# A change to a kernel

A Trainium2 kernel in raw Bass. Each change is traced through the code before it is run; then its result is given, and at the end why.

## The inputs

From the reference program:

~~~python
D_MODEL = 1024
BATCH = 1
SEQ = 256
DEPTH = 2
GRID_W = 64
CTX_LEN = 256
NA_HEAD_DIM = 64
NA_HEADS = (D_MODEL // 2) // NA_HEAD_DIM
NA_WIDTH = NA_HEADS * NA_HEAD_DIM
NA_KH = 8
NA_KW = 16
ML_HEAD_DIM = 128
ML_HEADS = (D_MODEL // 2) // ML_HEAD_DIM
ML_WIDTH = ML_HEADS * ML_HEAD_DIM
ML_CHUNK = 128
ML_GATE_CAP = 15.0
AB_IN_WIDTH = 3 * NA_WIDTH + 4 * ML_WIDTH + 4 * ML_HEADS
RW_HEAD_DIM = 64
RW_HEADS = D_MODEL // RW_HEAD_DIM
RW_DECAY_LORA = 64
RW_AAA_LORA = 64
RW_GATE_LORA = 160
RW_GN_EPS = 64e-5
D_FF = 4 * D_MODEL
ROPE_BASE = 10000.0
NORM_EPS = 1e-6
DEPTH_2 = 1
CHUNK = 64
CONV_K = 4
GDN_HEADS = D_MODEL // 128
GDN_DK = 128
GDN_DV = 128
GDN_QK = GDN_HEADS * GDN_DK
GDN_V = GDN_HEADS * GDN_DV
GDN_CONV_CH = 2 * GDN_QK + GDN_V
SSD_P = 64
SSD_HEADS = D_MODEL // SSD_P
SSD_G = 2
SSD_N = 128
SSD_INNER = SSD_HEADS * SSD_P
SSD_BC = SSD_G * SSD_N
SSD_CONV_CH = SSD_INNER + 2 * SSD_BC
MIX_WIDTH = GDN_V + SSD_INNER
N_EXPERTS = 32
TOP_K = 4
D_FF_2 = D_MODEL
def setup_inputs(seed=0):
    out = dict(first_inputs(seed))
    for name, value in second_inputs(seed + 1).items():
        if name != "x":
            out[name + "_2"] = value
    return out
def setup_inputs(seed=0):
    import zlib
    import numpy as np
    out = dict(_drawn_inputs(seed))
    spreads = {}
    factors = {'na_q_norm': 8.0,
     'na_k_norm': 8.0,
     'na_rpb': 8.0,
     'ml_head_norm': 3.933,
     'rw_w1': 8.0,
     'rw_w2': 8.0,
     'rw_a0': 3.806,
     'rw_lnx_w': 3.173,
     'rw_lnx_b': 6.42,
     'norm2_g_2': 3.041,
     'ssd_d_2': 8.0}
    for name, (base, spread) in spreads.items():
        noise = np.random.default_rng([zlib.crc32(name.encode()), seed]).standard_normal(out[name].shape)
        drawn = base * np.exp(spread * noise) if base else spread * noise
        out[name] = jnp.asarray(drawn.astype(out[name].dtype))
    for name, factor in factors.items():
        out[name] = (out[name] * factor).astype(out[name].dtype)
    return out
~~~

## The kernel

This version passes the check below. Parts that the changes do not touch are left out, as marked.

~~~python
import math
from contextlib import ExitStack
import numpy as np
import concourse.bass as bass
from concourse import mybir
F32 = mybir.dt.float32
U32 = mybir.dt.uint32
I32 = mybir.dt.int32
BF16 = mybir.dt.bfloat16
F32R = mybir.dt.float32r
ALU = mybir.AluOpType
ACT = mybir.ActivationFunctionType
AX = mybir.AxisListType
P = 128
D = 1024
# ... lines 16 to 21 left out
SLOTS = 3
SLOT = KT * 512
NA_H, NA_D = 8, 64
# ... lines 25 to 28 left out
RW_H, RW_D = 16, 64
# ... lines 30 to 36 left out
N_EXP, TOP_K = 32, 4
SWI_ALPHA, SWI_LIMIT = 1.702, 7.0
LEVELS = 7
# ... lines 40 to 60 left out
CH = 64
C2_ID, C2_LOS, C2_UPS, C2_LO, C2_UP = range(5)
C2_LVL = 5
HALF_LEVELS = LEVELS - 1
# ... lines 65 to 69 left out
    for level in range(HALF_LEVELS):
# ... lines 71 to 121 left out
    def link(self, ins):
        self.mark(ins)
        self.wait()
# ... lines 125 to 127 left out
class Ring:
    def __init__(self, nc):
        self.nc = nc
        self.buf = nc.alloc_sbuf_tensor("ring", [P, SLOTS, SLOT], F32)
        self.rounded = rounded_alias(nc, self.buf)
        self.loaded = [nc.alloc_semaphore(f"ring_loaded_{i}") for i in range(SLOTS)]
        self.gemm_done = nc.alloc_semaphore("gemm_done")
        self.plan, self.after = [], []
# ... lines 136 to 155 left out
    def take(self, pe):
        i = self.used
        pe.wait_ge(self.loaded[i % SLOTS], 16 * (i // SLOTS + 1))
        self.used += 1
        return self.view(i)
# ... lines 161 to 176 left out
def rep(ap, n, at=1):
    x = ap.unsqueeze(at)
    shape = list(x.shape)
    shape[at] = n
    return x.to_broadcast(shape)
# ... lines 182 to 206 left out
    def take(self, pe, k):
        pe.wait_ge(self.s_low, k + 1)
        return self.parts(k)
# ... lines 210 to 229 left out
        banks = ph.ps("bank", [P, 8, 512])
# ... lines 231 to 303 left out
        self.row = ph.sb("mod_row", [P, 2, 512])
# ... lines 305 to 317 left out
    def copy(self, act, n):
        act.wait_ge(self.ring.gemm_done, self.done0 + n + 1)
        if n >= 2:
            act.wait_ge(self.s_mod, n - 1)
        self.g.nc.scalar.copy(self.row[:, n % 2, :], self.pr[:, n % 2, :]).then_inc(self.s_row, 1)
# ... lines 323 to 419 left out
def norm_T(g, name, tiles, dst, scale, shift, gain=None, off=0, fetch=None, modulate=None, lead=2, tokens=None):
# ... lines 421 to 513 left out
def turn(g, name, jobs, after=None):
# ... lines 515 to 562 left out
        banks = ph.ps("bank", [P, 8, 512])
# ... lines 564 to 664 left out
def ab_prepare(g, pa, pb, rows, rope, gates, bm, win, rpb_cols, window, const, modulate):
    nc, ring = g.nc, g.ring
    with Phase(g, "abprep") as ph:
# ... lines 668 to 672 left out
        s_ms, s_rt, s_g, s_t = ph.sem("mean"), ph.sem("root"), ph.sem("gates"), ph.sem("tanh")
# ... lines 674 to 770 left out
def attention(g, proj, qT, kT, catT, bm):
    nc = g.nc
    scale = NA_D ** -0.5
    KINDS = ((2,), (3,), (0, 1))
    units = [(p, q) for p in range(NA_H // 2) for q in range(3)]
    N = len(units)
    with Phase(g, "attn") as ph:
# ... lines 778 to 781 left out
        S = ph.ps("scores", [P, 3, 2, 512])
        O = ph.ps("outT", [P, 2, 512])
        s_s, s_mx, s_e, s_r, s_dg, s_t = (ph.sem(n) for n in ("scores", "max", "exp", "inverse_sum", "diagonal", "turned"))
# ... lines 785 to 791 left out
        with nc.Block() as block:
            @block.vector
            def _(dve):
                ch = Chain(dve, own)
                v = nc.vector
                def top(u):
# ... lines 798 to 800 left out
                    if q < 2:
                        lat = S[:, u % 3, :, 256:512]
# ... lines 803 to 842 left out
            def _(act):
                def exps(u):
                    p, q = units[u]
                    act.wait_ge(s_mx, u + 1)
                    if u >= 2:
                        act.wait_ge(s_t, u - 1)
                    w = 512 // len(KINDS[q])
                    for a in range(2):
                        for k in range(len(KINDS[q])):
                            j = a * len(KINDS[q]) + k
                            sl = slice(w * k, w * k + w)
                            ins = nc.scalar.activation(pr[:, u % 2, a, sl], S[:, u % 3, a, sl], ACT.Exp,
                                                       bias=st[:, u % 3, 1, j:j + 1], scale=scale,
                                                       accum_out=st[:, u % 3, 2, j:j + 1])
                    ins.then_inc(s_e, 1)
# ... lines 858 to 966 left out
def mlstm(g, proj, qT, kT, rowo, colg, sel, head_row, hs, back):
# ... lines 968 to 981 left out
    with Phase(g, "mlstm") as ph:
# ... lines 983 to 1003 left out
        with nc.Block() as block:
            @block.vector
            def _(dve):
# ... lines 1007 to 1012 left out
                def diagonal(u):
# ... lines 1014 to 1017 left out
                    for s in range(TT):
                        ins = v.tensor_scalar(w_of(u, s, slice(s * P, s * P + P)), gb[:, d, s * P:(s + 1) * P], colg[:, s, 2 * d, h:h + 1], 0.0,
                                              ALU.add, ALU.min)
                    ins.then_inc(s_dg, 1)
                def product(u):
# ... lines 1023 to 1025 left out
                    for s in range(TT):
                        dve.wait_ge(s_raw, TT * h + (s + 1 if s < 2 else TT))
                        for cols in runs(used[d][s]):
                            w = w_of(u, s, cols)
                            ins = v.tensor_tensor(w, raw_of(s, cols), w, ALU.mult)
                    ins.then_inc(s_w, 1)
# ... lines 1032 to 1074 left out
            def _(act):
# ... lines 1076 to 1080 left out
                def exps(u):
                    h, d = units[u]
                    act.wait_ge(s_dg, u + 1)
                    nc.scalar.activation(diag_of(u), diag_of(u), ACT.Exp).then_inc(s_dx, 1)
                    for s in range(TT):
                        for cols in runs([t for t in used[d][s] if t != s]):
                            ins = nc.scalar.activation(w_of(u, s, cols), gb[:, d, cols], ACT.Exp,
                                                       bias=colg[:, s, 2 * d, h:h + 1])
                    ins.then_inc(s_x, 1)
# ... lines 1090 to 1192 left out
def rw_project(g, mu, krow, lw, bias_rows, scr, low_w, low_a, sg0, sg1, b16, pick, s_st, stage):
# ... lines 1194 to 1197 left out
    N = len(units)
    chunk_end = [sum((u[0], u[1]) <= (p, c) for u in units) for p in range(3) for c in range(2)]
    KK_UNITS = 2 * TT
    with Phase(g, "rwproj") as ph:
# ... lines 1202 to 1212 left out
        banks = ph.ps("bank", [P, BANKS, 512])
# ... lines 1214 to 1227 left out
        with nc.Block() as block:
# ... lines 1229 to 1353 left out
            def _(dve):
                ch = Chain(dve, own)
                v = nc.vector
                def mix(m):
                    p, t = mixes[m]
                    col = PROJ[p][1]
                    for kt in range(KT):
                        ins = v.scalar_tensor_tensor(out=xs[:, kt, tok(t)], in0=xx[:, kt, tok(t)], scalar=mu[:, col, kt:kt + 1],
                                                     in1=g.xT[:, kt, tok(t)], op0=ALU.mult, op1=ALU.add)
                    ins.then_inc(s_mix, 1)
# ... lines 1364 to 1368 left out
                def sums(u):
                    dve.wait_ge(s_sq, u + 1)
                    v.tensor_reduce(ss[:, 0, 8 * u:8 * u + 8], heads8(sq[:, 0:512]), AX.X, ALU.add).then_inc(s_ss, 1)
# ... lines 1372 to 1427 left out
DECAY = math.exp(-0.5)
def rw_chunks(g, scr, low_w, low_a, w2, a2, ctab, b16, pick, rows, y, coef, tables, s_stored):
    nc = g.nc
    M8 = KT
    with Phase(g, "rwkv") as ph:
        ldk = ph.sb("loaded", [P, 3, D])
        K_, KK_, R_ = range(3)
        vs = [g.x[:, b, :] for b in range(2)]
        at = [ph.sb(f"A{b}", [P, D]) for b in range(2)]
        bt = [ph.sb(f"B{b}", [P, D]) for b in range(2)]
        kt_ = [ph.sb(f"K{b}", [P, D]) for b in range(2)]
        rt = g.tmp
        tr = g.xT[:, :, :].rearrange("p a b -> p (a b)").rearrange("p (q a b) -> p q a b", q=4, a=M8)
        st = [ph.sb(f"state{b}", [P, M8, CH]) for b in range(3)]
        pc = [ph.sb(f"chunk_decay{b}", [P, M8, 2]) for b in range(2)]
        L, X, Y, T, Lo, MT, RB, RK = ([ph.sb(f"{n}{l}", [P, M8, CH]) for l in range(2)]
                                      for n in ("L", "X", "Y", "T", "Lo", "mat_KA", "mat_BR", "mat_KR"))
        banks = [ph.ps(f"lane{l}", [P, 4, 512]) for l in range(2)]
        n = lambda x: ph.sem(x)
        two = lambda x: [ph.sem(f"{x}{l}") for l in range(2)]
        s_ldk, s_ldv, s_til = n("k_loaded"), n("v_loaded"), n("tilde")
        s_wl, s_al, s_tot, s_cum = n("w_logits"), n("a_logits"), n("totals"), n("cum")
        s_sw, s_sa, s_pc, s_ei, s_at, s_ea = n("w"), n("a"), n("chunk_decay"), n("exp_in"), n("cum_before"), n("exp_a")
        s_tr, s_trd, s_tra = n("turned"), n("turned_by_v"), n("turned_by_a")
        s_pl, s_pm, s_prb, s_prk = two("prod_L"), two("prod_M"), two("prod_RB"), two("prod_RK")
        s_x0, s_l, s_m, s_rb, s_rk, s_mask = two("X0"), two("L"), two("M"), two("RB"), two("RK"), n("masked")
        s_lo, s_t, s_tc, s_yr, s_yc, s_xr, s_xc = (two("level"), two("T"), two("T_copied"), two("Y_ready"),
                                                  two("Y_copied"), two("X_ready"), two("X_copied"))
        s_mv, s_mvc, s_w, s_wc, s_u, s_uc = two("MV"), two("MV_copied"), two("W"), two("W_copied"), two("U"), two("U_copied")
        s_pt, s_ptc, s_g, s_gc, s_qt, s_qtc = two("PT"), two("PT_copied"), two("G"), two("G_copied"), two("QT"), two("QT_copied")
        s_ch, s_s, s_y0, s_y, s_yo, own = n("chain"), n("state"), two("y_local"), two("y"), two("y_out"), n("v_chain")
        steps = [(0, t) for t in (0, 1, 2, 3)] + [(1, t) for t in (1, 0, 3, 2)]
        N = len(steps)
        lat = lambda i: steps[i][1] >= 2
        last_of_dir = lambda i: i % 4 == 3
        order = lambda i: (0, 1) if steps[i][0] == 0 else (1, 0)
        cs = lambda c: slice(CH * c, CH * c + CH)
        lanes = lambda tile: tile.rearrange("p (m l c) -> p m l c", l=2, c=CH)
        small = lambda b: ctab[:, b * CH:(b + 1) * CH]
        wide = lambda b: ctab[:, N_SMALL * CH + b * P:N_SMALL * CH + (b + 1) * P]
        chunk_of = ctab[:, N_SMALL * CH + 2 * P:N_SMALL * CH + 2 * P + 2]
# ... lines 1469 to 1478 stand in the diff
            def _(sync):
                for i, (d, t) in enumerate(steps):
                    if i:
                        sync.wait_ge(s_til, i)
                    for q, name in enumerate(("k", "kk", "r")):
                        if i == 0:
                            continue
                        if name == "r" and not lat(i):
# ... lines 1487 to 1490 left out
                        sync.dma_start(ldk[:, q, :], scr[name][t - (2 if name == "r" else 0)]).then_inc(s_ldk, 16)
                    if i >= 2:
                        sync.wait_ge(s_g[1], i - 1)
                    if i >= 2 and lat(i - 2):
                        sync.wait_ge(s_y0[1], sum(lat(j) for j in range(i - 1)))
# ... lines 1496 to 1500 left out
            def _(pool):
# ... lines 1502 to 1504 left out
                for i, (d, t) in enumerate(steps):
                    masks = [(m, l) for m in (RB, RK) for l in range(2)] if lat(i) else []
                    incl = small(C2_UP if d == 0 else C2_LO)
                    for k in range(1, HALF_LEVELS):
                        for l in range(2):
                            take(s_l[l] if k == 1 else s_t[l])
                            v.tensor_tensor(Lo[l][:, :, :], L[l][:, :, :],
                                            rep(small(C2_LVL + HALF_LEVELS * d + k), M8), ALU.mult).then_inc(s_lo[l], 1)
# ... lines 1513 to 1519 left out
            def _(pe):
# ... lines 1521 to 1555 left out
                def products(i):
                    A, B, K, R = range(4)
                    jobs = ((A, B, 0, s_pl), (K, A, 3, s_pm), (B, R, 1, s_prb), (K, R, 2, s_prk))
                    for lhs, rh, q, s in jobs[:4 if lat(i) else 2]:
                        for m in range(M8):
                            for l, c in QUADS:
                                mm = nc.tensor.matmul(banks[l][cs(c), q, m * CH:m * CH + CH], tr[cs(l), lhs, m, cs(c)],
                                                      tr[cs(l), rh, m, cs(c)], start=True, stop=True)
                                if m == M8 - 1 and c != l:
                                    mm.then_inc(s[l], 1)
                def first_level(i, l):
                    take(s_x0[l])
                    take(s_l[l])
                    if lat(i):
                        take(s_rb[l])
# ... lines 1571 to 1605 stand in the diff
                        for c in range(2):
                            mm = nc.tensor.matmul(banks[l][cs(c), 3, m * CH:m * CH + CH], MT[l][cs(c), m, :],
                                                  lanes(vs[i % 2])[cs(c), m, l, :], start=True, stop=True)
                    mm.then_inc(s_mv[l], 1)
                def solve(i, l):
# ... lines 1611 to 1623 stand in the diff
                    b, k, v = (lanes(x) for x in (bt[i % 2][:, :], kt_[i % 2][:, :], vs[i % 2]))
                    w = lanes(at[i % 2][:, :])
                    for l in range(2):
                        take(s_wc[l])
                    for m in range(M8):
                        for c, l in QUADS:
                            mm = nc.tensor.matmul(banks[c][cs(l), 1, m * CH:m * CH + CH], w[cs(c), m, l, :], b[cs(c), m, l, :],
# ... lines 1631 to 1704 left out
                for i in range(N):
                    nxt = i + 1 < N
# ... lines 1707 to 1748 left out
                        turn_in(i + 1, q)
                    if nxt:
                        turned(i + 1, nq - 2, nq)
                    if lat(i):
                        for l in range(2):
                            take(s_yo[l])
# ... lines 1755 to 1761 stand in the diff
                        take(s)
                        nc.scalar.activation(dst[i % 2][:, j * 512:j * 512 + 512], banks[j][:, 3, :], ACT.Sigmoid).then_inc(done, 1)
                def decay(i):
                    take(s_tot)
                    nc.scalar.activation(pc[i % 2][:, :, :], banks[0][:, 3, 0:16].rearrange("p (a b) -> p a b", b=2),
                                         ACT.Exp, scale=-DECAY).then_inc(s_pc, 1)
                def exps(i):
# ... lines 1769 to 1780 stand in the diff
                        nc.scalar.copy(tr[:, q, 4:8, :], banks[1][:, (3, 0)[q % 2], :].rearrange("p (a b) -> p a b", a=4))\
                            .then_inc(s_tra, 1)
                def copy(dst, src, ready, done):
                    take(ready)
                    nc.scalar.copy(dst, heads(src)).then_inc(done, 1)
                for name in ("w2", "a2", "masks"):
                    tables[name].issue(act)
                act.dma_start(ldk[:, K_, :], scr["k"][steps[0][1]]).then_inc(s_ldk, 16)
                act.dma_start(ldk[:, KK_, :], scr["kk"][steps[0][1]]).then_inc(s_ldk, 16)
# ... lines 1790 to 1795 left out
                exps(0)
                exp_a(0)
                turned(0, 0, 4 if lat(0) else 3)
                for i in range(N):
                    nxt = i + 1 < N
                    if lat(i):
                        for l in range(2):
                            copy(RB[l][:, :, :], banks[l][:, 1, :], s_prb[l], s_rb[l])
# ... lines 1804 to 1830 stand in the diff
                        copy(lanes(at[i % 2][:, :])[:, :, l, :], banks[l][:, 0, :], s_w[l], s_wc[l])
                    for c in range(2):
                        copy(T[c][:, :, :], banks[c][:, 3, :], s_g[c], s_gc[c])
                    if nxt:
                        turned(i + 1, 0, 4 if lat(i + 1) else 3)
            @block.vector
            def _(dve):
                ch, take = Chain(dve, own), Take(dve)
                v = nc.vector
                def mix_k(i):
                    k = kt_[i % 2][:, :]
                    take(s_sa, 2)
                    take(s_ldk, 16 * (3 if lat(i) else 2))
                    if i == 0:
                        tables["ka"].wait(dve)
                        tables["masks"].wait(dve)
                    ch.link(v.scalar_tensor_tensor(out=k, in0=bt[i % 2][:, :], scalar=-1.0, in1=rows["ka"],
# ... lines 1848 to 1859 stand in the diff
                    for j in range(2):
                        take(s_ei, 2 if lat(i) else 1)
                        sl = slice(j * 512, j * 512 + 512)
                        ch.mark(v.tensor_tensor(at[i % 2][:, sl], banks[j][:, 3, :], at[i % 2][:, sl], ALU.subtract))
                    ch.wait()
                    v.sem_inc(s_at, 1)
                def scale(i):
                    e_a, e_i, e_r = (tr[:, q, :, :].rearrange("p a b -> p (a b)") for q in range(3))
                    a, b, k = at[i % 2][:, :], bt[i % 2][:, :], kt_[i % 2][:, :]
                    ch.mark(v.tensor_tensor(b, b, e_i, ALU.mult))
                    ch.mark(v.tensor_tensor(k, k, e_i, ALU.mult))
                    if lat(i):
                        ch.mark(v.tensor_tensor(rt[:, :], ldk[:, R_, :], e_r, ALU.mult))
                    take(s_ea)
                    ch.mark(v.scalar_tensor_tensor(out=a, in0=e_a, scalar=-1.0, in1=ldk[:, KK_, :], op0=ALU.mult, op1=ALU.mult))
                    ch.wait()
                    v.sem_inc(s_til, 1)
                def turned(i, first, last):
                    for q in range(first, last):
                        take(s_tr, 2)
                        v.tensor_copy(tr[:, q, 0:4, :], banks[0][:, (3, 0)[q % 2], :].rearrange("p (a b) -> p a b", a=4))\
                            .then_inc(s_trd, 1)
                def chain(i, j):
                    c = order(i)[j]
                    new = st[(2 * i + j + 1) % 3][:, :, :]
                    take(s_ch)
                    take(s_gc[c])
# ... lines 1887 to 1894 stand in the diff
                for i, (d, t) in enumerate(steps):
                    nxt = i + 1 < N
                    if i % 4 == 0:
                        v.memset(st[(2 * i) % 3][:, :, :], 0.0).then_inc(s_s, 1)
                    strict_lo, strict_up = (C2_LOS, C2_UPS) if d == 0 else (C2_UPS, C2_LOS)
                    level0 = small(C2_LVL + HALF_LEVELS * d)
                    for l in range(2):
                        take(s_pl[l])
                        ch.link(v.tensor_tensor(Lo[l][:, :, :], heads(banks[l][:, 0, :]), rep(level0, M8), ALU.mult))
                        v.tensor_tensor(T[l][:, :, :], Lo[l][:, :, :], rep(small(C2_ID), M8), ALU.add).then_inc(s_x0[l], 1)
                        take(s_x0[l])
                        v.tensor_tensor(L[l][:, :, :], heads(banks[l][:, 0, :]), rep(small(strict_lo), M8), ALU.mult)\
                            .then_inc(s_l[l], 1)
                    for l in range(2):
# ... lines 1909 to 1937 stand in the diff
                    for c in order(i):
# ... lines 1939 to 1944 stand in the diff
                            v.tensor_tensor(Lo[c][:, :, :], heads(banks[c][:, 0, :]), tr[:, 3, :, cs(c)], ALU.add)\
                                .then_inc(s_qtc[c], 1)
                    chain(i, 0)
                    if nxt:
                        turned(i + 1, 0, 1)
# ... lines 1950 to 1964 left out
def rw_readout(g, y, coef, v, rows, sg0, sg1, g2a, g2b, out, modulate):
    nc = g.nc
    with Phase(g, "rwread") as ph:
# ... lines 1968 to 1972 left out
        with nc.Block() as block:
# ... lines 1974 to 1996 left out
            def _(dve):
                ch = Chain(dve, own)
                m.zero(dve)
                heads = lambda a: a.rearrange("p (h d) -> p h d", h=RW_H)
# ... lines 2001 to 2012 left out
                for t in range(2):
# ... lines 2014 to 2022 left out
                    for j in range(2):
                        dve.wait_ge(s_mm, 2 * t + j + 1)
                        sl = slice(j * 512, j * 512 + 512)
# ... lines 2026 to 2028 left out
def gd_conv(g, feat, taps, bias, x_high, x_low):
# ... lines 2030 to 2033 left out
    with Phase(g, "gdconv") as ph:
# ... lines 2035 to 2040 left out
        banks = ph.ps("bank", [P, 5, 512])
# ... lines 2042 to 2054 left out
        with nc.Block() as block:
# ... lines 2056 to 2135 left out
            def _(dve):
                ch = Chain(dve, own)
                def scale(n):
                    dve.wait_ge(s_sp, n + 1)
                    if n == 0:
                        dve.wait_ge(s_out, NH)
                    v = feat[:, 2 * n:2 * n + 2, :]
                    nc.vector.scalar_tensor_tensor(out=v, in0=v, scalar=P ** -0.5 if 2 * n < GD_H else 1.0,
                                                   in1=spread[:, n % 2, :].rearrange("p (a b) -> p a b", a=2),
                                                   op0=ALU.mult, op1=ALU.mult).then_inc(s_unit, 1)
                for k in range(DEPTH):
                    weights.low(dve, k)
                for f in range(F):
# ... lines 2149 to 2153 left out
                    for j in range(1, 4):
                        ins = nc.vector.scalar_tensor_tensor(out=a, in0=pad[:, f % 4, j:j + 256],
# ... lines 2156 to 2159 left out
                        else:
                            ins.then_inc(s_acc, 1)
# ... lines 2162 to 2174 left out
def gd_gates(g, p2, rows, beta, dt, ga, cums):
    nc = g.nc
    with Phase(g, "gdgates") as ph:
# ... lines 2178 to 2182 left out
        with nc.Block() as block:
# ... lines 2184 to 2204 left out
            def _(act):
                act.wait_ge(s_z, 1)
                nc.scalar.activation(az[:, :, :], az[:, :, :], ACT.Exp, scale=-1.0).then_inc(s_a, 1)
# ... lines 2208 to 2210 left out
                nc.scalar.activation(ea[:, :], rows[:, 24:48], ACT.Exp).then_inc(s_a, 1)
# ... lines 2212 to 2220 left out
def gd_chunks(g, feat, ktok, vtok, beta, ga, cums, og, table):
    nc = g.nc
    with Phase(g, "gdn") as ph:
        M8 = GD_H
# ... lines 2225 to 2230 left out
        L, X, Y, T, Lo = ([ph.sb(f"{n}{i}", [P, M8, CH]) for i in range(2)] for n in ("L", "X", "Y", "T", "Lo"))
        us = [ph.sb(f"U{l}", [P, 4, P]) for l in range(2)]
        st = [g.tmp[:, 512 * l:512 * l + 512].rearrange("p (h c) -> p h c", h=4) for l in range(2)]
        ex = ph.sb("exps", [P, 3, 2, 8])
# ... lines 2235 to 2240 left out
        banks = [ph.ps(f"lane{l}", [P, 4, 512]) for l in range(2)]
        own, s_c, s_ce = ph.sem("chain"), ph.sem("cols"), ph.sem("cols_exp")
        two = lambda x: [ph.sem(f"{x}{l}") for l in range(2)]
        s_wide, s_gb, s_dif, s_pos, s_expL, s_neg, s_expT = (two(x) for x in ("wide", "gb", "dif", "pos", "expL", "neg", "expT"))
        s_row, s_mL, s_mT, s_L, s_M, s_rhs = (two(x) for x in ("rowmask", "decL", "decT", "L", "M", "rhs"))
        s_l0, s_x0, s_lo, s_t, s_tc, s_yr, s_yc, s_xr, s_xc = (two(x) for x in (
            "L0", "X0", "level", "T", "T_copied", "Y_ready", "Y_copied", "X_ready", "X_copied"))
        s_join, s_joinc, s_off, s_full, s_zero = two("join"), two("join_copied"), two("off"), two("full"), ph.sem("zeroed")
# ... lines 2249 to 2251 left out
        cs = lambda c: slice(CH * c, CH * c + CH)
        other = lambda m, c: cs(c if m % 2 == 0 else 1 - c)
        place = lambda m: 4 * (1 - m % 2) + m // 2
        T_of = lambda i, m: T[i][:, 4 * (m % 2) + m // 2, :]
        Y_of = lambda i, m: Y[i][:, place(m), :]
        t_bank = lambda i, m: banks[i][:, m % 2, 64 * (m // 2):64 * (m // 2) + 64]
        y_bank = lambda i, m: banks[i][:, 1 - m % 2, 256 + 64 * (m // 2):320 + 64 * (m // 2)]
        pair = lambda tile: tile.rearrange("p (q a) c -> p q (a c)", q=2)
        cells = [(i, l) for i in range(2) for l in range(2)]
        with nc.Block() as block:
# ... lines 2262 to 2266 left out
            def _(dve):
# ... lines 2268 to 2293 left out
                def start(i):
                    for l in range(2):
                        take(s_L[l])
                    v.tensor_tensor(Lo[i][:, :, :], L[i][:, :, :], rep(levels[:, 0, :], M8), ALU.mult).then_inc(s_l0[i], 1)
                    take(s_l0[i])
                    v.tensor_tensor(T[i][:, :, :], Lo[i][:, :, :], rep(ident[:, :], M8), ALU.add).then_inc(s_x0[i], 1)
# ... lines 2300 to 2329 left out
                for k in range(HALF_LEVELS):
                    for i in range(2):
                        take(s_yr[i])
                        if k:
                            v.tensor_tensor(pair(Y[i][:, :, :]), banks[i][:, 0:2, 256:512], pair(Y[i][:, :, :]), ALU.add)\
                                .then_inc(s_yc[i], 1)
                        else:
                            take(s_xc[i])
                            take.n[s_xc[i].name] += HALF_LEVELS - 1
                            v.tensor_copy(pair(Y[i][:, :, :]), banks[i][:, 0:2, 256:512]).then_inc(s_yc[i], 1)
                for i in range(2):
                    take(s_yc[i], HALF_LEVELS)
                    for c in range(2):
                        v.tensor_copy(Yf[i][cs(c), :, cs(c)], Y[i][cs(c), :, :]).then_inc(s_full[i], 1)
                for i in range(2):
                    take(s_off[i])
                    v.tensor_copy(Yf[i][cs(0), :, cs(1)].rearrange("p (q a) c -> p q a c", q=2),
                                  banks[i][cs(0), 0:2, 256:512].rearrange("p q (a c) -> p q a c", c=CH)).then_inc(s_full[i], 1)
# ... lines 2348 to 2371 left out
            def _(pool):
# ... lines 2373 to 2393 left out
                for k in range(1, HALF_LEVELS):
                    for i in range(2):
                        take(s_yr[i] if k == 1 else s_t[i])
                        v.tensor_tensor(Lo[i][:, :, :], L[i][:, :, :], rep(levels[:, k, :], M8), ALU.mult).then_inc(s_lo[i], 1)
            @block.scalar
            def _(act):
                take = Take(act)
                def decays(i, l):
# ... lines 2402 to 2406 left out
                    nc.scalar.activation(decL[l], decL[l], ACT.Exp, scale=-1.0).then_inc(s_expL[l], 1)
                    nc.scalar.activation(decT[i][l], dif[l], ACT.Relu, scale=-1.0).then_inc(s_neg[l], 1)
                    take(s_neg[l])
                    nc.scalar.activation(decT[i][l], decT[i][l], ACT.Exp, scale=-1.0).then_inc(s_expT[l], 1)
                take(s_c, 2)
                nc.scalar.activation(ex[:, 0, :, :], cums[:, 0:2, 0:8], ACT.Exp).then_inc(s_ce, 1)
                nc.scalar.activation(ex[:, 1, :, :], ex[:, 1, :, :], ACT.Exp).then_inc(s_ce, 1)
                for i, l in cells:
                    decays(i, l)
                for i in range(2):
                    take(s_yr[i])
                    for q in range(2):
                        ins = nc.scalar.copy(X[i][:, :, :].rearrange("p (a q) c -> p a q c", q=2)[:, :, q, :],
                                             banks[i][:, 1 + q, 0:256].rearrange("p (a c) -> p a c", c=CH))
                    ins.then_inc(s_xc[i], 1)
                for k in range(1, HALF_LEVELS):
                    for i in range(2):
                        take(s_t[i])
                        nc.scalar.copy(pair(T[i][:, :, :]), banks[i][:, 0:2, 0:256]).then_inc(s_tc[i], 1)
                    for i in range(2):
                        take(s_xr[i])
                        nc.scalar.copy(X[i][:, :, :], banks[i][:, 2, :].rearrange("p (m c) -> p m c", m=M8)).then_inc(s_xc[i], 1)
                for i in range(2):
                    take(s_join[i])
                    for q in range(2):
                        nc.scalar.copy(T[i][cs(q), 4 * q:4 * q + 4, :],
                                       banks[i][cs(q), q, 0:256].rearrange("p (a c) -> p a c", c=CH)).then_inc(s_joinc[i], 1)
# ... lines 2434 to 2734 left out
        banks = ph.ps("bank", [P, 4, 512])
# ... lines 2736 to 2762 left out
def router(g, rw, rb, iota, bdown, acc, rank, topg, XgT, table, S, gsel):
    nc = g.nc
    with Phase(g, "router") as ph:
# ... lines 2766 to 2782 left out
        two = ph.sb("over_two_items", [N_EXP, P])
# ... lines 2784 to 2786 left out
        pt = ph.ps("small", [P, 2, 512])
        pb = ph.ps("wide", [P, 4, 512])
        s_ld, s_l, s_t, s_e, s_g, s_gt, s_gc, s_b, own = (ph.sem(x) for x in (
# ... lines 2790 to 2953 left out
def experts(g, w_gu, w_down, b_gu, XgT, table, y_dram):
    nc, ring = g.nc, g.ring
    base = ring.used
    U, V, C = GU_UNITS, DN_UNITS, 256
    assert SLOTS == 3 and ring.issued == base + SLOTS
    with Phase(g, "experts") as ph:
# ... lines 2960 to 2974 left out
        s_t, s_tc, s_y, s_st, s_end = (ph.sem(x) for x in ("turned", "turned_copied", "y", "stored", "end"))
        def unit(u):
            if u < 2 * SLOTS:
                flat = ring.buf[:, (base + u // 2) % SLOTS, (u % 2) * 2048:(u % 2) * 2048 + 2048]
            elif u < U:
                flat = g.xT[:, :, :].rearrange("p a b -> p (a b)")[:, (u - 6) * 2048:(u - 5) * 2048]
# ... lines 2981 to 3228 left out
def layer0(g, a, ident, const, x_in):
# ... lines 3230 to 3232 left out
    with ExitStack() as outer:
        osb = lambda n, s, dt=F32: outer.enter_context(nc.sbuf_tensor(n, s, dt))
        pb = osb("projB", [P, TT, 2064])
        gates = osb("gates", [P, TT, 16])
        small = osb("small", [P, 16 + 64 + 64])
# ... lines 3238 to 3278 left out
    with ExitStack() as outer:
        osb = lambda n, s, dt=F32: outer.enter_context(nc.sbuf_tensor(n, s, dt))
# ... lines 3281 to 3287 left out
def layer1(g, a):
# ... lines 3289 to 3292 left out
    with ExitStack() as outer:
        osb = lambda n, s, dt=F32: outer.enter_context(nc.sbuf_tensor(n, s, dt))
# ... lines 3295 to 3349 left out
def block2(g, a, out):
    nc = g.nc
    mod = lambda j, t: g.mods[0][:, 8 * j:8 * j + 8, 0]
    with ExitStack() as outer:
        osb = lambda n, s, dt=F32: outer.enter_context(nc.sbuf_tensor(n, s, dt))
        gains = osb("gains", [P, 2, KT])
        with ExitStack() as mid:
            msb = lambda n, s, dt=F32: mid.enter_context(nc.sbuf_tensor(n, s, dt))
# ... lines 3358 to 3420 left out
def program(nc, a, out, parts=(0, 1, 2), x_out=None):
# ... lines 3422 to 3425 left out
    g.xT = nc.alloc_sbuf_tensor("xT", [P, KT, 512], F32)
    g.xT_low = rounded_alias(nc, g.xT)
    g.tmp = nc.alloc_sbuf_tensor("tmp", [P, D], F32)
# ... lines 3429 to 3524 left out
~~~

## The check

Each version is built for the chip and then run in the instruction-level simulator with its race detector on. The run must end, and the outputs must be finite and agree with the reference within bounds. A version can fail by a data race, a semaphore race, a deadlock, NaN or inf, wrong values, a read of memory that it has not written, or a refusal by the build. The simulator fills memory that was never written with NaN and refuses most reads of bytes that still belong to an earlier tile.

## Change 1, to the kernel above

~~~diff
--- before.py
+++ after.py
@@ -1469,10 +1469,22 @@
         heads = lambda ap: ap.rearrange("p (m c) -> p m c", m=M8)
         QUADS = ((0, 0), (1, 1), (0, 1), (1, 0))
         other = lambda m, c: cs(c if m % 2 == 0 else 1 - c)
-        T_of = lambda l, m: T[l][:, 4 * (m % 2) + m // 2, :]
-        Y_of = lambda l, m: Y[l][:, 4 * (1 - m % 2) + m // 2, :]
-        t_bank = lambda l, m: banks[l][:, m % 2, 64 * (m // 2):64 * (m // 2) + 64]
-        y_bank = lambda l, m: banks[l][:, 1 - m % 2, 256 + 64 * (m // 2):320 + 64 * (m // 2)]
+        odd = lambda k, m: m % 2 if k % 2 else (m // 2) % 2
+        nth = lambda k, m: m // 2 if k % 2 else 2 * (m // 4) + m % 2
+        cross = lambda k, m: odd(k, m) ^ odd(k + 1, m) if k else m % 2
+        at_level = lambda k, m, c: cs(c ^ odd(k, m))
+        T_of = lambda k, l, m: T[l][:, 4 * odd(k, m) + nth(k, m), :]
+        Y_of = lambda k, l, m: Y[l][:, 4 * (1 - odd(k, m)) + nth(k, m), :]
+        X_of = lambda k, l, m: X[l][:, 4 * (1 - cross(k - 1, m)) + m // 2, :]
+        flat = lambda l: banks[l][:, :, :].rearrange("p a b -> p (a b)")
+        t_bank = lambda k, l, m: flat(l)[:, 512 * odd(k, m) + 64 * nth(k, m):512 * odd(k, m) + 64 * nth(k, m) + 64]
+        y_at = lambda k, m: 256 + 512 * (2 - odd(k, m)) + 64 * nth(k, m)
+        y_bank = lambda k, l, m: flat(l)[:, y_at(k, m):y_at(k, m) + 64]
+        x_at = lambda k, m: 256 + 768 * (1 - cross(k, m)) + 64 * (m // 2)
+        x_bank = lambda k, l, m: flat(l)[:, x_at(k, m):x_at(k, m) + 64]
+        x_both = lambda l: flat(l)[:, 256:1792].rearrange("p (q s) -> p q s", q=2)[:, :, 0:256]
+        quarters = lambda tile: tile.rearrange("p (q a) c -> p q a c", q=2)
+        in_turn = lambda f: [m for two in zip([m for m in range(M8) if not f(m)], [m for m in range(M8) if f(m)]) for m in two]
         pair = lambda tile: tile.rearrange("p (q a) c -> p q (a c)", q=2)
         with nc.Block() as block:
             @block.sync
@@ -1571,35 +1583,36 @@
                         take(s_rk[l])
                     for m in range(M8):
                         for c in range(2):
-                            mm = nc.tensor.matmul(y_bank(l, m)[cs(c), :], T[l][cs(c), m, :], small(C2_ID)[cs(c), :],
+                            mm = nc.tensor.matmul(y_bank(0, l, m)[cs(c), :], T[l][cs(c), m, :], small(C2_ID)[cs(c), :],
                                                   start=True, stop=True)
                     for q in range(2):
                         for c in range(2):
                             z = T[l][cs(c), :, :].rearrange("p (a q) c -> p a q c", q=2)[:, :, q, :]
-                            mm = nc.tensor.matmul(banks[l][other(q, c), 1 + q, 0:256], small(C2_ID)[cs(c), :], z,
+                            mm = nc.tensor.matmul(x_both(l)[cs(c ^ q), 1 - q, :], small(C2_ID)[cs(c), :], z,
                                                   start=True, stop=True)
                     mm.then_inc(s_yr[l], 1)
                 def level_t(k, l):
                     take(s_lo[l])
                     take(s_yc[l])
-                    for m in range(M8):
+                    for m in in_turn(lambda m: odd(k, m)):
                         for c in range(2):
-                            mm = nc.tensor.matmul(t_bank(l, m)[other(m, c), :], Lo[l][cs(c), m, :],
-                                                  Y_of(l, m)[cs(c), :], start=True, stop=True)
+                            mm = nc.tensor.matmul(t_bank(k, l, m)[at_level(k, m, c), :], Lo[l][cs(c), m, :],
+                                                  Y_of(k - 1, l, m)[cs(c), :], start=True, stop=True)
                     mm.then_inc(s_t[l], 1)
                 def level_yx(k, l):
                     take(s_tc[l])
                     take(s_xc[l])
-                    for m in range(M8):
-                        for c in range(2):
-                            mm = nc.tensor.matmul(y_bank(l, m)[cs(c), :], X[l][other(m, c), m, :],
-                                                  T_of(l, m)[other(m, c), :], start=True, stop=True)
+                    for m in in_turn(lambda m: odd(k, m)):
+                        for row in range(2):
+                            c = row ^ odd(k, m)
+                            mm = nc.tensor.matmul(y_bank(k, l, m)[cs(c), :], X_of(k, l, m)[cs(row), :],
+                                                  T_of(k, l, m)[cs(row), :], start=True, stop=True)
                     mm.then_inc(s_yr[l], 1)
                     if k < HALF_LEVELS - 1:
-                        for m in range(M8):
-                            for c in range(2):
-                                mm = nc.tensor.matmul(banks[l][other(m, c), 2, m * CH:m * CH + CH], T_of(l, m)[other(m, c), :],
-                                                      X[l][other(m, c), m, :], start=True, stop=True)
+                        for m in in_turn(lambda m: cross(k, m)):
+                            for row in range(2):
+                                mm = nc.tensor.matmul(x_bank(k, l, m)[cs(row ^ cross(k, m)), :], T_of(k, l, m)[cs(row), :],
+                                                      X_of(k, l, m)[cs(row), :], start=True, stop=True)
                         mm.then_inc(s_xr[l], 1)
                 def mask_times_v(i, l):
                     for m in range(M8):
@@ -1611,13 +1624,13 @@
                     take(s_yc[l])
                     for m in range(M8):
                         for c in range(2):
-                            mm = nc.tensor.matmul(banks[l][cs(c), 0, m * CH:m * CH + CH], Y_of(l, m)[cs(c), :],
+                            mm = nc.tensor.matmul(banks[l][cs(c), 0, m * CH:m * CH + CH], Y_of(HALF_LEVELS - 1, l, m)[cs(c), :],
                                                   lanes(at[i % 2][:, :])[cs(c), m, l, :], start=True, stop=True)
                     mm.then_inc(s_w[l], 1)
                     take(s_mvc[l])
                     for m in range(M8):
                         for c in range(2):
-                            mm = nc.tensor.matmul(banks[l][cs(c), 2, m * CH:m * CH + CH], Y_of(l, m)[cs(c), :],
+                            mm = nc.tensor.matmul(banks[l][cs(c), 2, m * CH:m * CH + CH], Y_of(HALF_LEVELS - 1, l, m)[cs(c), :],
                                                   L[l][cs(c), m, :], start=True, stop=True)
                     mm.then_inc(s_u[l], 1)
                 def carry(i):
@@ -1755,7 +1768,7 @@
             @block.scalar
             def _(act):
                 take = Take(act)
-                flat = lambda q: tr[:, q, :, :].rearrange("p a b -> p (a b)")
+                exp_of = lambda q: tr[:, q, :, :].rearrange("p a b -> p (a b)")
                 def sigmoid(i, which):
                     dst, s, done = ((at, s_wl, s_sw), (bt, s_al, s_sa))[which]
                     for j in range(2):
@@ -1769,12 +1782,12 @@
                     for j in range(2):
                         take(s_cum)
                         sl = slice(j * 512, j * 512 + 512)
-                        nc.scalar.activation(flat(1)[:, sl], banks[j][:, 3, :], ACT.Exp, scale=DECAY).then_inc(s_ei, 1)
+                        nc.scalar.activation(exp_of(1)[:, sl], banks[j][:, 3, :], ACT.Exp, scale=DECAY).then_inc(s_ei, 1)
                         if lat(i):
-                            nc.scalar.activation(flat(2)[:, sl], banks[j][:, 3, :], ACT.Exp, scale=-DECAY).then_inc(s_ei, 1)
+                            nc.scalar.activation(exp_of(2)[:, sl], banks[j][:, 3, :], ACT.Exp, scale=-DECAY).then_inc(s_ei, 1)
                 def exp_a(i):
                     take(s_at)
-                    nc.scalar.activation(flat(0), at[i % 2][:, :], ACT.Exp, scale=-DECAY).then_inc(s_ea, 1)
+                    nc.scalar.activation(exp_of(0), at[i % 2][:, :], ACT.Exp, scale=-DECAY).then_inc(s_ea, 1)
                 def turned(i, first, last):
                     for q in range(first, last):
                         take(s_tr, 2)
@@ -1804,27 +1817,25 @@
                             copy(RK[l][:, :, :], banks[l][:, 2, :], s_prk[l], s_rk[l])
                     for l in range(2):
                         take(s_yr[l])
-                        for q in range(2):
-                            ins = nc.scalar.copy(X[l][:, :, :].rearrange("p (a q) c -> p a q c", q=2)[:, :, q, :],
-                                                 banks[l][:, 1 + q, 0:256].rearrange("p (a c) -> p a c", c=CH))
-                        ins.then_inc(s_xc[l], 1)
-                        take.n[s_yr[l].name] += HALF_LEVELS - 1
+                        nc.scalar.copy(pair(X[l][:, :, :]), x_both(l)).then_inc(s_xc[l], 1)
                     if nxt:
                         sigmoid(i + 1, 0)
                     for k in range(1, HALF_LEVELS):
-                        for l in range(2):
-                            take(s_t[l])
-                            nc.scalar.copy(pair(T[l][:, :, :]), banks[l][:, 0:2, 0:256]).then_inc(s_tc[l], 1)
                         if nxt:
                             if k == 1:
                                 sigmoid(i + 1, 1)
-                            if k == 3:
-                                exps(i + 1)
-                        if nxt:
                             if k == 2:
                                 decay(i + 1)
                             if k == 3:
+                                exps(i + 1)
+                            if k == 4:
                                 exp_a(i + 1)
+                        for l in range(2):
+                            take(s_yr[l])
+                            nc.scalar.copy(pair(Y[l][:, :, :]), banks[l][:, 1:3, 256:512]).then_inc(s_yc[l], 1)
+                            if k < HALF_LEVELS - 1:
+                                take(s_xr[l])
+                                nc.scalar.copy(pair(X[l][:, :, :]), x_both(l)).then_inc(s_xc[l], 1)
                     for l in range(2):
                         copy(L[l][:, :, :], banks[l][:, 3, :], s_mv[l], s_mvc[l])
                     for l in range(2):
@@ -1848,12 +1859,14 @@
                                                    op0=ALU.add, op1=ALU.mult))
                     ch.link(v.scalar_tensor_tensor(out=k, in0=k, scalar=1.0, in1=ldk[:, K_, :],
                                                    op0=ALU.add, op1=ALU.mult))
+                def mix_b(i):
                     ch.link(v.tensor_tensor(bt[i % 2][:, :], bt[i % 2][:, :], ldk[:, KK_, :], ALU.mult))
+                def bonus_first(i):
+                    ch.link(v.tensor_tensor(rt[:, :], ldk[:, R_, :], kt_[i % 2][:, :], ALU.mult))
                 def bonus(i):
                     d, t = steps[i]
                     if i == 2:
                         tables["rk"].wait(dve)
-                    ch.link(v.tensor_tensor(rt[:, :], ldk[:, R_, :], kt_[i % 2][:, :], ALU.mult))
                     ch.link(v.tensor_tensor(rt[:, :], rt[:, :], rows["rk"], ALU.mult))
                     ch.link(v.tensor_reduce(coef[:, d, t - 2, :], rt[:, :].rearrange("p (h d) -> p h d", h=RW_H), AX.X, ALU.add))
                 def before(i):
@@ -1887,8 +1900,7 @@
                     ch.link(v.tensor_tensor(new, heads(banks[c][:, 1, :]), T[c][:, :, :], ALU.add))
                     v.tensor_tensor(new, new, rep(pc[i % 2][:, :, c], CH, 2), ALU.mult).then_inc(s_s, 1)
                 mix_k(0)
-                if lat(0):
-                    bonus(0)
+                mix_b(0)
                 before(0)
                 scale(0)
                 turned(0, 0, 4 if lat(0) else 3)
@@ -1909,29 +1921,27 @@
                         take(s_pm[l])
                         v.tensor_tensor(MT[l][:, :, :], heads(banks[l][:, 3, :]), rep(small(strict_up), M8), ALU.mult)\
                             .then_inc(s_m[l], 1)
-                    for k in range(HALF_LEVELS):
+                    for l in range(2):
+                        take(s_yr[l])
+                        take.n[s_yr[l].name] += HALF_LEVELS - 1
+                        v.tensor_copy(pair(Y[l][:, :, :]), banks[l][:, 1:3, 256:512]).then_inc(s_yc[l], 1)
+                    for k in range(1, HALF_LEVELS):
                         for l in range(2):
-                            take(s_yr[l])
-                            if k:
-                                v.tensor_tensor(pair(Y[l][:, :, :]), banks[l][:, 0:2, 256:512], pair(Y[l][:, :, :]), ALU.add)\
-                                    .then_inc(s_yc[l], 1)
-                                if k < HALF_LEVELS - 1:
-                                    take(s_xr[l])
-                                    v.tensor_tensor(X[l][:, :, :], heads(banks[l][:, 2, :]), X[l][:, :, :], ALU.add)\
-                                        .then_inc(s_xc[l], 1)
-                            else:
-                                take(s_xc[l])
-                                take.n[s_xc[l].name] += HALF_LEVELS - 2
-                                v.tensor_copy(pair(Y[l][:, :, :]), banks[l][:, 0:2, 256:512]).then_inc(s_yc[l], 1)
+                            take(s_t[l])
+                            v.tensor_tensor(quarters(T[l][:, :, :]),
+                                            banks[l][:, 0:2, 0:256].rearrange("p q (a c) -> p q a c", c=CH),
+                                            rep(rep(small(C2_ID), 4), 2), ALU.add).then_inc(s_tc[l], 1)
                         if nxt:
                             if k == 1:
                                 mix_k(i + 1)
-                            if k == 2 and lat(i + 1):
-                                bonus(i + 1)
+                            if k == 2:
+                                mix_b(i + 1)
                             if k == 3:
                                 before(i + 1)
-                            if k == 4:
-                                scale(i + 1)
+                            if k == 4 and lat(i + 1):
+                                bonus_first(i + 1)
+                    if nxt and lat(i + 1):
+                        bonus(i + 1)
                     for l in range(2):
                         take(s_u[l])
                         v.tensor_copy(L[l][:, :, :], heads(banks[l][:, 2, :])).then_inc(s_uc[l], 1)
@@ -1939,6 +1949,8 @@
                         take(s_pt[c])
                         v.tensor_tensor(X[c][:, :, :], heads(banks[c][:, 1, :]), rep(small(C2_ID), M8), ALU.add)\
                             .then_inc(s_ptc[c], 1)
+                    if nxt:
+                        scale(i + 1)
                     if lat(i):
                         for c in order(i):
                             take(s_qt[c])
~~~

### Trace

1. Hunks in order.
 - Helpers: `T_of`, `Y_of`, `t_bank`, `y_bank` gain a level index; `odd`, `nth`, `cross`, `X_of`, `x_both`, `quarters`, `in_turn` are new. T stays in banks 0 and 1, columns 0:256; Y and X move in the lane's PSUM.
 - PE: `first_level`, `level_t`, `level_yx` use the new places, and `level_t` and `level_yx` the new matmul order.
 - `solve`: reads `Y_of(HALF_LEVELS - 1, ...)`.
 - ACT: `flat` is renamed `exp_of`; X copy becomes one instruction; ACT now copies Y and X on levels 1 to 5 and no longer T; `exps`, `decay`, `exp_a` shift.
 - DVE: `mix_k` and `bonus` are split; `bonus(0)` goes; DVE copies Y at level 0, adds the identity into T on levels 1 to 5; the wait on `s_xc` goes; `scale(i + 1)` moves after the PT step.

2. Index check. For k odd, `odd` is m%2 and `nth` is m//2; for k even, `odd` is 1 for m = 2, 3, 6, 7 and `nth` runs 0..3 in each class (m = 0, 1, 4, 5 give 0, 1, 2, 3). T slot 4*odd+nth matches bank odd, column 64*nth. `y_at` is 768+64*nth for odd=1 (bank 1, columns 256 up) and 1280+64*nth for odd=0 (bank 2, columns 256 up). The copy of `banks[l][:, 1:3, 256:512]` puts bank b in slots 4*(b-1), which is `Y_of`'s 4*(1-odd). These agree.

3. X places. `x_both` takes flat 256:512 (bank 0, upper half) and 1024:1280 (bank 2, lower half). `x_at` gives 256 for cross=1 and 1024 for cross=0, and `X_of` has slots 0..3 and 4..7 in that order. For k>=1 cross=1 holds for m = 1, 2, 5, 6, whose m//2 are 0, 1, 2, 3. Rows: T of level k lies at c^odd(k); X after level 1 lies at c^odd(1)^cross(1) = c^odd(2). The row halves meet at every level. At k=1, cross(0)=m%2=odd(1). `in_turn` zips classes of 4 and 4, so no m is dropped.

4. Counts per step. `s_yr`: 1+5 increments; ACT takes 1+5; DVE takes 1 and adds 5 to its count. `s_xr`: 4 increments (k=1..4), 4 takes by ACT. `s_xc`: 1+4 from ACT, PE takes 5. `s_tc`: 5 from DVE, 5 taken. `s_yc`: 1 from DVE, 5 from ACT, PE takes 5 in `level_t` and 1 in `solve`; the ACT ones come only after a PE matmul that waited on the DVE one. These balance.

5. SBUF hazards. Does DVE overwrite T while the PE reads it in the previous level's X matmuls? DVE waits `s_t` of the next level, set by a later matmul, and the Trainium skill's TensorE page says matmuls start and complete in program order. Does ACT overwrite X under the X matmuls? It waits `s_xr`, on the last of them. Y is overwritten after `s_yr`, later than the `level_t` that read it. All three are closed by bytes.

6. Do row tiles collide in one bank and quadrant? In `level_t`, bank 0 takes row c to quadrant half c, bank 1 takes row c to 1-c. In `level_yx`, bank 2 takes straight rows for both Y (odd=0) and X (cross=0), bank 1 flipped, bank 0 flipped. Inside one group each bank half has one row tile. That appears to be the purpose of the layout.

7. Level 0 evacuation, with banks written out. `s_yr` is incremented once, after both Y and X matmuls. ACT then runs `nc.scalar.copy(pair(X[l][:, :, :]), x_both(l))`, reading banks 0 and 2 on all partitions. DVE, on the same `s_yr`, runs `v.tensor_copy(pair(Y[l][:, :, :]), banks[l][:, 1:3, 256:512])`, reading banks 1 and 2. Does anything order the two? In the old code DVE did `take(s_xc[l])` first, while ACT read banks 1 and 2 and DVE 0 and 1: the shared bank was 1, and that wait covered it. The new DVE lines take only `s_yr[l]`. ACT then increments `s_xc`, which only PE takes; DVE's `s_yc` goes to PE. Bank 2 is read by two engines, at columns 0:256 and 256:512, with nothing between them. The PSUM page of the Trainium skill counts reads against reads, at disjoint columns, as a collision.

8. Levels 1 to 4, lane 0, k=1. PE ends the Y matmuls with `mm.then_inc(s_yr[l], 1)` and, with no wait, goes on to the X matmuls: `in_turn` gives cross=0 first, m=0, into flat 1024:1088, which is bank 2, and 8 of the 16 X matmuls (4 m, 2 rows) go to bank 2 on both partition halves. ACT, released by that same `s_yr`, copies `banks[l][:, 1:3, 256:512]`, which includes bank 2. Could a later wait hold ACT? Before it are only `take(s_yr[l])` and the previous ACT work; `take(s_xr[l])` stands after the Y copy. So a PE write and an ACT read of bank 2, same quadrants, are unordered. Before the change Y was read from banks 0 and 1 while X went to bank 2, so they were apart.

9. One more pair of the same kind: ACT increments `s_yc` with the Y copy, then reads X from banks 0 and 2. `level_t(k + 1, l)` takes `s_lo` and `s_yc`, not `s_xc`, and writes banks 0 and 1. Bank 0 is then written at 0:256 while ACT may read 256:512. The PE loop's order in the left-out lines could delay this but the printed waits do not order it.

10. Remaining places. T's add takes a PSUM input and a broadcast SBUF constant, a single PSUM tensor input, legal; shapes are [P,2,4,64] on all three. `flat` in the outer scope is reached by lambdas defined there, and the ACT local is renamed. `mix_b` still follows `mix_k`'s read of `bt`. `bonus_first` writes `rt`, `bonus` reduces it, and only afterwards does `scale` rewrite it. `lat(0)` is false as step 0 has t=0, so the dropped `bonus(0)` was dead. ACT's `exp_a(i + 1)` at k=4 needs `s_at` from DVE's `before` at k=3, which needs ACT's `exps` at k=3: no cycle appears. `scale`'s later place against the PE's turns depends on left-out lines.

11. Weighing. Values, counts and bytes fit. The bank accesses do not: step 8 releases ACT into bank 2 just as the PE begins writing it, at every level from 1 to 4 on both lanes, and step 7 comes earlier, at level 0. Neither has a semaphore in between. The forecast is a PSUM bank conflict reported by the race detector, first at the level-0 X and Y copies or the first X matmuls of level 1. The remaining doubt is whether the detector judges by bank or by bytes only; the removed `s_xc` wait in passing code had no byte to protect, which speaks for banks.

Verdict before the run: it fails with a data race (chance of passing: 14 in 100).

### Result

The version failed with a data race.

~~~text
PsumBankConflict: PSUM bank conflict (core 0): Activation READ(rwkv_psum_lane0) and the earlier DVE READ(rwkv_psum_lane0) both use PSUM bank 2, partitions 0-31, and nothing orders them: the earlier instruction is DVE instruction #975 and engine Activation is only synchronized with DVE instructions through #969.
Prior Instruction I-17162 : DVE TensorCopy wait:S[rwkv_Y_ready0]>=1 out=[dt.float32@rwkv_Y0_set:[[512, 128], [1, 512]]] in=[dt.float32@rwkv_psum_lane0_set+768:[[2048, 128], [512, 2], [1, 256]]]  update:S[rwkv_Y_copied0]++1
Current Instruction I-16497 : ACT TensorCopy wait:S[rwkv_Y_ready0]>=1 out=[dt.float32@rwkv_X0_set:[[512, 128], [1, 512]]] in=[dt.float32@rwkv_psum_lane0_set+256:[[2048, 128], [768, 2], [1, 256]]]  update:S[rwkv_X_copied0]++1
~~~

## Trying a fix

Step 7's pair: DVE I-17162 (`+768`, stride 512) and Activation I-16497 (`+256`, stride 768) meet in bank 2, partitions 0-31, with only `rwkv_Y_ready0` awaited. The repair restores DVE's `s_xc` wait and adds waits for steps 8 and 9, since three banks cannot separate X from Y.

~~~diff
--- before.py
+++ after.py
@@ -1595,4 +1595,5 @@
                     take(s_lo[l])
                     take(s_yc[l])
+                    take(s_xc[l])
                     for m in in_turn(lambda m: odd(k, m)):
                         for c in range(2):
@@ -1602,5 +1603,4 @@
                 def level_yx(k, l):
                     take(s_tc[l])
-                    take(s_xc[l])
                     for m in in_turn(lambda m: odd(k, m)):
                         for row in range(2):
@@ -1833,7 +1833,8 @@
                         for l in range(2):
                             take(s_yr[l])
+                            if k < HALF_LEVELS - 1:
+                                take(s_xr[l])
                             nc.scalar.copy(pair(Y[l][:, :, :]), banks[l][:, 1:3, 256:512]).then_inc(s_yc[l], 1)
                             if k < HALF_LEVELS - 1:
-                                take(s_xr[l])
                                 nc.scalar.copy(pair(X[l][:, :, :]), x_both(l)).then_inc(s_xc[l], 1)
                     for l in range(2):
@@ -1925,4 +1926,6 @@
                         take(s_yr[l])
                         take.n[s_yr[l].name] += HALF_LEVELS - 1
+                        take(s_xc[l])
+                        take.n[s_xc[l].name] += HALF_LEVELS - 2
                         v.tensor_copy(pair(Y[l][:, :, :]), banks[l][:, 1:3, 256:512]).then_inc(s_yc[l], 1)
                     for k in range(1, HALF_LEVELS):
~~~

DVE now reads bank 2 after ACT's X copy, ACT reads Y after the last X matmul, and `level_t` writes bank 0 only after X has left it. The `s_xc` count stays 5 on PE, and on DVE it is 1 plus 4. The X matmuls wait on nothing after the Y matmuls, so no cycle appears. The main risk is the later `scale(i + 1)`, whose order against the PE's turns rests on left-out lines. Chance of passing: 77 in 100.

The patched version passed the check.

The run confirms that the patched version passes; it was not run on a chip, and the waits for steps 8 and 9 were not tested alone. The patch cures the fault. It gives up the level-0 overlap of the two copies, that of the Y copy with the X matmuls, and that of the X copy with the next `level_t`; in this layout each of these pairs shares a bank. "three banks cannot separate X from Y" is too wide: from level 1 on the old layout did, with Y in banks 0 and 1 and X in bank 2; only at level 0 did the two share a bank, bank 1.

## Why change 1 failed

The PSUM page of the Trainium skill decides it: two engines may not use one bank and quadrant unordered, reads against reads at disjoint columns included. Before the change DVE's `take(s_xc[l])` kept the two copies apart. On trn2 overlapping reads raise `PSUM_COLLISION` and mostly return wrong data, so a run on the chip can give wrong values when they overlap in time (not run).

The trace in hindsight. Step 7 decided it.

Step 1 is false in "ACT now copies Y and X on levels 1 to 5": the X copy stands under `k < HALF_LEVELS - 1`, so it runs on levels 1 to 4.

Step 11 is false in "had no byte to protect". In the old code `level_t` took only `s_lo` and `s_yc` before writing bank 1, columns 0:256, which ACT's X copy read; the `s_xc` wait ordered that through `s_yc`.

The message settles step 11's doubt: the detector judges by bank. Steps 8 and 9 name further faults that the patched version does not have; neither is in the message. Steps 9 and 10 leave a point to unseen lines.

To carry over. When a change moves PSUM results to other banks, list for each semaphore which engines it releases and which banks each then touches, and check that some chain of waits still orders the two wherever two engines touch one bank in the same quadrant, reads included.
